# A change to a kernel

A Trainium2 kernel in raw Bass. Each change is traced through the code before it is run; then its result is given, and at the end why.

## The inputs

From the reference program:

~~~python
D_MODEL = 2048
BATCH = 1
SEQ = 256
DEPTH = 2
DEC_BATCH = 8
DEC_SEQ = 4
PAST_LEN = 2048
PAGE_SIZE = 128
N_MIXERS = 2
HEAD_SIZE = 64
N_HEADS = D_MODEL // HEAD_SIZE
DECAY_LORA = max(32, int(round(D_MODEL ** 0.5 * 1.8 / 32)) * 32)
AAA_LORA = max(32, int(round(D_MODEL ** 0.5 * 1.8 / 32)) * 32)
MV_LORA = max(32, int(round(D_MODEL ** 0.5 * 1.3 / 32)) * 32)
GATE_LORA = max(32, int(round(D_MODEL ** 0.8 * 0.6 / 32)) * 32)
GN_EPS = 64e-5
LN_EPS = 1e-5
POOL_WINDOWS = (2, 4, 8, 16)
POOL_GROUPS = len(POOL_WINDOWS)
POOL_GROUP_WIDTH = D_MODEL // POOL_GROUPS
POOL_BUF = max(POOL_WINDOWS) - 1
D_FF = int(math.ceil(8 * D_MODEL / 3 / 256)) * 256
ALPHA = (2 * DEPTH) ** 0.25
BETA = (8 * DEPTH) ** -0.25
N_RWKV = (DEPTH + N_MIXERS - 1) // N_MIXERS
N_POOL = DEPTH // N_MIXERS
kernel_name = "rwkv7_pool_interleaved_deepnorm_step"
_drawn_inputs = setup_inputs
def setup_inputs(seed: int = 0) -> dict:
    key = jax.random.key(seed)
    ks = iter(jax.random.split(key, 40))
    nrm = lambda shape, s: jax.random.normal(next(ks), shape, jnp.float32) * s
    D, H, N = D_MODEL, N_HEADS, HEAD_SIZE
    G, W = POOL_GROUPS, POOL_GROUP_WIDTH
    nv = max(N_RWKV - 1, 1)
    return {
        "x_prompt": nrm((BATCH, SEQ, D), 1.0),
        "x_sample": nrm((DEC_BATCH, DEC_SEQ, D), 1.0),
        "state_wkv": nrm((N_RWKV, DEC_BATCH, H, N, N), 0.3),
        "state_shift": nrm((N_RWKV, DEC_BATCH, D), 1.0),
        "state_pool": nrm((N_POOL, DEC_BATCH, POOL_BUF, D), 1.0),
        "ln_g": 1.0 + nrm((DEPTH, 2, D), 0.05),
        "ln_b": nrm((DEPTH, 2, D), 0.02),
        "rw_mu": jax.random.uniform(next(ks), (N_RWKV, 6, D), jnp.float32),
        "rw_wr": nrm((N_RWKV, D, D), D ** -0.5),
        "rw_wk": nrm((N_RWKV, D, D), D ** -0.5),
        "rw_wv": nrm((N_RWKV, D, D), D ** -0.5),
        "rw_wo": nrm((N_RWKV, D, D), D ** -0.5 * BETA),
        "rw_w0": jax.random.uniform(next(ks), (N_RWKV, D), jnp.float32, -3.0, 1.0),
        "rw_w1": nrm((N_RWKV, D, DECAY_LORA), D ** -0.5),
        "rw_w2": nrm((N_RWKV, DECAY_LORA, D), 0.1 * DECAY_LORA ** -0.5),
        "rw_a0": nrm((N_RWKV, D), 0.1),
        "rw_a1": nrm((N_RWKV, D, AAA_LORA), D ** -0.5),
        "rw_a2": nrm((N_RWKV, AAA_LORA, D), 0.3 * AAA_LORA ** -0.5),
        "rw_v0": nrm((nv, D), 0.1),
        "rw_v1": nrm((nv, D, MV_LORA), D ** -0.5),
        "rw_v2": nrm((nv, MV_LORA, D), 0.3 * MV_LORA ** -0.5),
        "rw_g1": nrm((N_RWKV, D, GATE_LORA), D ** -0.5),
        "rw_g2": nrm((N_RWKV, GATE_LORA, D), GATE_LORA ** -0.5),
        "rw_kk": 0.85 + nrm((N_RWKV, D), 0.05),
        "rw_ka": 1.0 + nrm((N_RWKV, D), 0.05),
        "rw_rk": nrm((N_RWKV, H, N), 0.1),
        "rw_gn_g": 1.0 + nrm((N_RWKV, D), 0.05),
        "rw_gn_b": nrm((N_RWKV, D), 0.02),
        "pool_w": nrm((N_POOL, G, W, W), W ** -0.5 * BETA),
        "pool_scale": 1.0 + nrm((N_POOL, D), 0.1),
        "ffn_w_in": nrm((DEPTH, D, 2 * D_FF), D ** -0.5),
        "ffn_w_down": nrm((DEPTH, D_FF, D), D_FF ** -0.5 * BETA),
    }
def setup_inputs(seed=0):
    import zlib
    import numpy as np
    out = dict(_drawn_inputs(seed))
    spreads = {}
    factors = {'rw_w1': 5.821, 'rw_w2': 5.273, 'rw_kk': 12.206, 'rw_gn_g': 5.953, 'rw_gn_b': 21.806}
    for name, (base, spread) in spreads.items():
        noise = np.random.default_rng([zlib.crc32(name.encode()), seed]).standard_normal(out[name].shape)
        drawn = base * np.exp(spread * noise) if base else spread * noise
        out[name] = jnp.asarray(drawn.astype(out[name].dtype))
    for name, factor in factors.items():
        out[name] = (out[name] * factor).astype(out[name].dtype)
    return out
~~~

## The kernel

This version passes the check below. Parts that the changes do not touch are left out, as marked.

~~~python
from contextlib import ExitStack
import numpy as np
import concourse.bass as bass
from concourse import mybir
F32 = mybir.dt.float32
F32R = mybir.dt.float32r
ACT = mybir.ActivationFunctionType
ALU = mybir.AluOpType
D = 2048
SEQ = 256
NSEQ, NSTEP = 8, 4
NS = NSEQ * NSTEP
T = SEQ + NS
# ... lines 14 to 16 left out
P = 128
KC = D // P
FC = FF // P
HG = FC // 2
HH2 = HG // 2
# ... lines 22 to 25 left out
LN_EPS = 1e-5
GN_EPS = 64e-5
DECAY = -float(np.exp(-0.5))
CH = 64
SLAB = dict(first=4, ffn0=24, pool=176, ffn1=180)
OUT = dict(first=0, o=20, ffn0=36, pool=156, ffn1=172)
FFN_SLABS, FFN_OUTS = 76, 60
# ... lines 33 to 45 left out
MU_ROW = dict(r=0, w=1, k=2, v=3, a=4, g=5)
# ... lines 47 to 84 left out
    def __init__(self, eng, sem, per=0):
        self.eng, self.sem, self.per, self.i, self.n = eng, sem, per, 0, 0
# ... lines 87 to 93 left out
def build(nc, x_prompt, x_sample, state_wkv, state_shift, state_pool, ln_g, ln_b, rw_mu, rw_wr, rw_wk, rw_wv,
# ... lines 95 to 98 left out
    with ctx:
        base = (nc.sbuf_base + 31) // 32 * 32
        place = {}
        def at(name, shape, dt, offset):
            n = 4
            for s in shape[1:]:
                n *= s
            place[name] = (offset, offset + n)
            return nc.alloc_sbuf_tensor_at(name, shape, dt, offset=base + offset)
        def after(name):
            return place[name][1]
        def sem(name):
            return ctx.enter_context(nc.semaphore(name))
        RAW = at("RAW", [P, 4, 2048], F32, 0)
        WH = at("WH", [P, 2, 2048], F32R, after("RAW"))
        WL = at("WL", [P, 2, 2048], F32R, after("WH"))
        X = at("X", [P, KC, T + 1], F32, after("WL"))
        XPS = at("XPS", [P, KC, NS], F32, after("X"))
        PAR = at("PAR", [P, 3 * P], F32, after("XPS"))
        OMU = at("OMU", [P, 96], F32, after("PAR"))
        CP = at("CP", [P, 4 * P], F32, after("OMU"))
        TM = at("TM", [P, 2, T], F32, after("CP"))
        LHH = at("LHH", [P, 4, T], F32R, after("TM"))
        LHL = at("LHL", [P, 4, T], F32R, after("LHH"))
        MH = [None, None]
        ML = [None, None]
        MH[0] = at("MH0", [P, KC, T], F32R, after("LHL"))
        ML[0] = at("ML0", [P, KC, T], F32R, after("MH0"))
        MH[1] = at("MH1", [P, KC, T], F32R, after("ML0"))
# ... lines 128 to 150 left out
        off = [0]
# ... lines 152 to 185 left out
        hid = place["MH1"][0]
        HH = at("HH", [P, HG, T], F32R, hid)
        HL = at("HL", [P, HG, T], F32R, after("HH"))
# ... lines 189 to 194 stand in the diff
        YN = at("YN", [P, KC, NS], F32, after("TR"))
        CI = at("CI", [P, 192], F32, max(after("YN"), after("HL")))
        DP = at("DP", [P, KC, T], F32, after("CI"))
        PAST = at("PAST", [P, D], F32, place["DP"][0])
        assert after("DP") <= after("XX")
        YROW = at("YROW", [P, 3, D], F32, place["LNS"][1])
        assert after("YROW") <= after("XX")
        PS = [ctx.enter_context(nc.psum_tensor(f"PS{i}", [P, 512], F32)) for i in range(8)]
        SUM = at("SUM", [P, T], F32, place["LHH"][0])
        IDN = CP[:, 0:P]
        AVG = CP[:, P:2 * P]
        HEADS = CP[:, 2 * P:3 * P]
        HEADAVG = CP[:, 3 * P:4 * P]
        cm = [0]
# ... lines 209 to 230 left out
        def par(name, c):
            return PAR[:, bass.ds(PCOL[name] + c, 1)]
# ... lines 233 to 248 left out
        out_free = sem("out_free")
# ... lines 250 to 276 left out
        final_stores = sem("final_stores")
# ... lines 278 to 356 left out
        def evicted(n):
            kind, at = OUTPUTS[n]
            return {"gate": (yg_ready, at + 1), "early": (early_ready, at + 1),
                    "late": (out_free, 4 + OUT["o"] + at + 1)}[kind]
        OUTPUTS = [("gate", c) for c in range(12)] + [("early", m) for m in range(KC)] + [("gate", c) for c in range(12, 16)]
# ... lines 362 to 370 stand in the diff
            sp.dma_start(CP[:, :], c_perm).then_inc(const_in, 16)
            for b in range(4):
                cols = slice(b * 512, (b + 1) * 512)
                sp.dma_start(XROW[:, b, 0:2, :], x_prompt[0][:, cols].rearrange("(a p) n -> p a n", p=P))\
# ... lines 375 to 377 left out
                sp.dma_start(XROW[NS:NS + NSEQ, b, 2, :], state_shift[0][:, cols]).then_inc(xrow_in[b], 16)
            def slab(s, slot, dst, src):
                sp.wait_ge(lo_ready, s + 1)
                sp.dma_start(dst, src).then_inc(raw_landed[slot], 16)
            for n, name in enumerate(FIRST):
# ... lines 383 to 390 left out
                if n == 3:
                    sp.wait_ge(x_ready, KC)
                    sp.dma_start(XKEEP, X[:, :, 1:T + 1]).then_inc(xkept, 16)
            sp.wait_ge(mt_ready, 5 * KC)
            def fetch(p):
                for j in range(PIECES):
                    slot = j % 3
                    sp.wait_ge(pc_lo, p * PIECES + (j + 1))
                    cs = bass.ds(p * P, P)
# ... lines 400 to 417 left out
            for e, (kind, m, a) in enumerate(UNITS):
# ... lines 419 to 426 left out
                if e == len(UNITS) - 1:
                    sp.wait_ge(wkv_done, 2)
# ... lines 429 to 432 left out
            def ffn(layer):
                w_down = ffn_w_down[layer]
                for g in range(2):
# ... lines 436 to 439 left out
                    with sp.Fori(0, KC // 2) as i:
                        for j in range(4):
                            r0 = (g * HG + (j % 2) * HH2) * P
                            slab(s + 2 * HG + 4 * i + j, j,
                                 RAW[:, j, 0:HH2 * P].rearrange("p (k m) -> p k m", k=HH2),
                                 w_down[r0:r0 + HH2 * P, bass.ds((2 * i + j // 2) * P, P)]
                                 .rearrange("(k p) m -> p k m", p=P))
            ffn(0)
            for j in range(4):
# ... lines 449 to 456 stand in the diff
            for j in range(4):
                pool.sem_inc(raw_landed[j], 16)
            pool.sem_inc(hi_ready, SLAB["first"])
            pool.sem_inc(lo_ready, SLAB["first"] + 4)
            pool.sem_inc(slab_used, SLAB["first"] + 2)
            pool.sem_inc(out_free, 4)
# ... lines 463 to 508 left out
            pool.wait_ge(slab_used, 2 + SLAB["ffn0"])
# ... lines 510 to 515 left out
                    results(z, i, True)
            for z in pairs:
                results(z, KC // 2 - 1, False)
# ... lines 519 to 549 stand in the diff
                pe.matmul(out, wh, xh, start=first, stop=False)
                pe.matmul(out, wh, xl, start=False, stop=False)
                return pe.matmul(out, wl, xh, start=False, stop=last)
            def take_slab(s):
                pe.wait_ge(lo_ready, s + 5)
            def take_bank(o):
                pe.wait_ge(out_free, o + 1)
# ... lines 557 to 609 left out
            def pair(z, p, i, part, done):
# ... lines 611 to 622 left out
                if part == DENSE:
                    def ready(steps, step, turn=0):
# ... lines 625 to 676 left out
                if part == FRONT:
# ... lines 678 to 707 left out
                    for t in range(2):
                        for h in range(2):
                            for r in range(2):
                                cs = slice(t * P + r * CH, t * P + (r + 1) * CH)
# ... lines 712 to 730 left out
                for lv in LEVELS[part]:
# ... lines 732 to 739 left out
                    if lv == 1:
                        for h in range(2):
                            pe.matmul(PA[lo32(h), 128:128 + HN], z.SM[hi32(h), 0:NS], z.TS[hi32(h), 2, :],
                                      start=True, stop=True)
                        for h in range(2):
                            ins = pe.matmul(PA[hr[h], 192:192 + NS], z.TS[lo32(h), 0, :], z.STT[lo32(h), :],
# ... lines 746 to 753 stand in the diff
                        await_step(z.dve, "uvx", i)
                        for h in range(2):
# ... lines 756 to 846 left out
            def units():
# ... lines 848 to 854 left out
                for e, (kind, m, a) in enumerate(UNITS):
                    pe.wait_ge(pc_lo, 3 + ALL + e + 1)
                    slot = e % SLOTS
                    if kind == "gate":
                        for c in range(2):
                            take_output(n)
                            for k in range(2):
                                cs = slice((2 * k + c) * P, (2 * k + c + 1) * P)
# ... lines 863 to 883 left out
            turns("pe", pair, out)
            for _ in out:
# ... lines 886 to 895 stand in the diff
                    for c in range(KC):
                        g = c // 4
# ... lines 898 to 908 stand in the diff
                    o0 = OUT[f"ffn{layer}"] + g * FFN_OUTS
                    def up(j, k):
                        return three(PS[j][:, 0:T], WH[:, j % 2, k * P:(k + 1) * P], WL[:, j % 2, k * P:(k + 1) * P],
                                     MH[0][:, k, :], ML[0][:, k, :], k == 0, k == KC - 1)
# ... lines 913 to 918 left out
                    if g == 0:
                        take_slab(s0 + 1)
                        take_bank(o0 + 1)
                        for k in range(KC):
                            pe.wait_ge(ln["lo"], HALVED[lnk] + k + 1)
# ... lines 924 to 932 left out
                    s1, o1 = s0 + 2 * HG, o0 + 2 * HG
                    hidden_before = 2 + (2 * layer + g) * HG
                    pe.wait_ge(hl_ready, hidden_before + HH2)
                    def outputs(i, js):
                        for j in js:
                            c = 4 * i + j // 2
                            take_slab(s1 + 8 * i + j)
                            if j % 2 == 0:
                                take_bank(o1 + c)
                            for k in range(HH2):
                                kk = (j % 2) * HH2 + k
                                if kk == HG - 1 and isinstance(i, int):
                                    pe.wait_ge(hl_ready, hidden_before + HG)
                                ins = three(PS[j // 2][:, 0:T], WH[:, j % 2, k * P:(k + 1) * P],
# ... lines 947 to 971 stand in the diff
                take_slab(SLAB["pool"] + j)
                for m in range(4):
                    o = OUT["pool"] + 4 * j + m
                    take_bank(o)
                    for k in range(4):
                        c = k * 512 + m * P
# ... lines 978 to 997 stand in the diff
        def _(act):
            def hi(q, j, s, n=2048, rows=P):
                act.wait_ge(raw_landed[j], 16 * (q + 1))
                act.wait_ge(slab_used, s + 1)
                act.activation(WH[0:rows, j % 2, 0:n], RAW[0:rows, j, 0:n], ACT.Copy).then_inc(hi_ready, 1)
            def mix_hi(name, c):
# ... lines 1004 to 1008 left out
                act.activation(MH[m][:, c, :], mixed, ACT.Copy).then_inc(mixhi_ready, 1)
            for c in range(KC):
                act.wait_ge(x_turned, c + 1)
                act.activation(X[:, c, 1:T + 1], PS[c % 6][:, 0:T], ACT.Copy).then_inc(x_ready, 1)
            act.wait_ge(omu_ready, 1)
            widths = [KC * DL if name in ("w", "a") else 2048 for name in FIRST]
            def first_hi(n):
                s = SLAB["first"] + n
                if n == 2:
                    act.wait_ge(raw_landed[s % 4], 16 * (s // 4 + 1))
                    act.activation(RH[:, :], RAW[:, s % 4, :], ACT.Copy).then_inc(hi_ready, 1)
                    return
                hi(s // 4, s % 4, s, widths[n])
            def low_rank(j, n, rows, f):
                act.wait_ge(slab_used, SLAB["first"] + 2 + n + 1)
# ... lines 1024 to 1078 left out
                        act.wait_ge(z.ndve.sem, z.ndve.value("cen", done))
                        z.nact.done(act.activation(z.YT, one(R, chunk(z, done)), ACT.Square), "sq")
                    if step == "var":
                        act.wait_ge(z.npe.sem, z.npe.value("var", done))
                        z.nact.done(act.activation(z.YT, PC[:, 0:T], ACT.Copy, bias=GN_EPS), "var")
                    if step == "sd":
                        act.wait_ge(z.nact.sem, z.nact.value("var", done))
# ... lines 1086 to 1188 left out
            def last_mix(c):
                if c % 4 == 0:
                    act.wait_ge(*place_given("v", c))
                act.activation(MIXV[:, c, :], X[:, c, 1:T + 1], ACT.Copy,
                               scale=OMU[:, MU_ROW["v"] * KC + c:MU_ROW["v"] * KC + c + 1]).then_inc(tm_ready, 1)
# ... lines 1194 to 1207 left out
            def units():
                unit_hi(2)
                n = 0
                for e in range(len(UNITS) + 1):
                    unit_hi(e + AHEAD)
                    if e:
                        kind, m, a = UNITS[e - 1]
                        if kind == "gate":
                            for c in range(2 * m, 2 * m + 2):
                                act.wait_ge(yg_ready, c + 1)
                                act.activation(MH[0][:, c, :], R[:, c, :], ACT.Copy).then_inc(ygh_ready, 1)
                        if kind == "early" and a == EARLY - 1:
                            act.wait_ge(pc_used, 3 + ALL + e)
                            act.activation(OP[:, m, :], (D0, D1)[m % 2][:, 0:T], ACT.Copy).then_inc(early_ready, 1)
# ... lines 1222 to 1224 left out
            for _ in out:
                pass
# ... lines 1227 to 1249 stand in the diff
                    s0 = SLAB[f"ffn{layer}"] + g * FFN_SLABS
                    o0 = OUT[f"ffn{layer}"] + g * FFN_OUTS
                    def up(i, last):
                        for j in range(4):
                            hi(s0 // 4 + i + (j + 2) // 4, (j + 2) % 4, s0 + 4 * i + j + 2,
                               HH2 * P if last and j >= 2 else 2048)
                            if j % 2:
# ... lines 1257 to 1261 left out
                                act.activation(TM[:, b, :], PS[j - 1][:, 0:T], ACT.Sigmoid).then_inc(sg_ready, 1)
                                act.wait_ge(hid_ready, n + 1)
                                act.activation(HH[:, bass.ds(hc, 1), :].rearrange("p a t -> p (a t)"), TM[:, b, :],
                                               ACT.Copy).then_inc(hh_ready, 1)
                    with act.Fori(0, HG // 2 - 1) as i:
# ... lines 1267 to 1283 stand in the diff
                act.activation(MH[0][:, gs, :], DP[:, gs, :], ACT.Copy).then_inc(pl["hi"], 1)
            def pool_alpha(g):
                xs = X[:, 4 * g:4 * g + 4, 1:T + 1]
                act.wait_ge(pl["trT"], g + 1)
                act.activation(xs, xs, ACT.Copy, scale=ALPHA).then_inc(pl["alpha"], 1)
# ... lines 1289 to 1292 left out
            for q in range(4):
                act.wait_ge(pl["trT"], q + 1)
                act.activation(TR[:, q * 512:(q + 1) * 512], PS[(7, 5)[q % 2]][0:48, :], ACT.Copy).then_inc(tr_ready, 1)
            pool_hi(1)
            pool_alpha(1)
            act.wait_ge(tr_ready, 4)
# ... lines 1299 to 1303 left out
            pool_hi(3)
            pool_slab(3)
# ... lines 1306 to 1315 stand in the diff
                dve.wait_ge(hi_ready, s + 1)
                dve.tensor_tensor(WL[0:rows, j % 2, 0:n], RAW[0:rows, j, 0:n], WH[0:rows, j % 2, 0:n].bitcast(F32),
                                  ALU.subtract).then_inc(lo_ready, 1)
            def mix(name, c):
                row = MU_ROW[name] * KC + c
                if MIX[name] * KC + c >= 2:
                    dve.wait_ge(mixlo_ready, MIX[name] * KC + c - 1)
                dve.scalar_tensor_tensor(out=TM[:, c % 2, :], in0=XX[:, c, :], scalar=PAR[:, row:row + 1],
                                         in1=X[:, c, 1:T + 1], op0=ALU.mult, op1=ALU.add).then_inc(mt_ready, 1)
# ... lines 1325 to 1330 left out
            dve.memset(X[:, :, 0:1], 0.0).then_inc(edge_ready, 1)
            dve.wait_ge(edge_ready, 1)
            for c in range(KC):
# ... lines 1334 to 1339 left out
                if c % 4 == 3:
                    cs = slice(c - 3, c + 1)
# ... lines 1342 to 1424 left out
                        dve.wait_ge(z.npe.sem, z.npe.value("mean", done))
                        dve.wait_ge(z.dve.sem, z.dve.value("yout", done))
                        z.ndve.done(dve.tensor_tensor(y, y, PB[:, 0:T], ALU.subtract), "cen")
                    if step == "rest":
                        dve.wait_ge(z.nact.sem, z.nact.value("sd", done))
# ... lines 1430 to 1432 left out
                        z.ndve.done(dve.tensor_tensor(y, y, z.BON, ALU.add), "done")
# ... lines 1434 to 1459 left out
                    link(dve.tensor_tensor_scan(z.CS[:, :], NOTSTART, z.SG, 0.0, ALU.mult, ALU.add), "cs")
# ... lines 1461 to 1590 left out
            def units():
# ... lines 1592 to 1596 left out
                for e in range(len(UNITS) + 2):
# ... lines 1598 to 1602 left out
                    if 0 < e <= len(UNITS):
# ... lines 1604 to 1607 left out
                                dve.wait_ge(z.ndve.sem, z.ndve.value("done", c // 2))
# ... lines 1609 to 1614 left out
                        if kind == "late":
                            dve.wait_ge(pc_used, 3 + ALL + e)
                            dve.tensor_tensor(X[:, m, 1:T + 1], X[:, m, 1:T + 1], (D0, D1)[m % 2][:, 0:T], ALU.add)\
                               .then_inc(out_free, 1)
                    unit_lo(e + AHEAD)
                    b = e - (len(UNITS) - KC)
                    if 0 <= b < 4:
                        cs = slice(4 * b, 4 * b + 4)
# ... lines 1623 to 1625 left out
                        dve.scalar_tensor_tensor(out=X[:, cs, 1:T + 1], in0=X[:, cs, 1:T + 1], scalar=ALPHA,
                                                 in1=OP[:, cs, :], op0=ALU.mult, op1=ALU.add).then_inc(added, 1)
# ... lines 1628 to 1632 left out
                dve.wait_ge(z.ndve.sem, z.ndve.value("done", KC // 2 - 1))
            dve.sem_inc(wkv_done, 1)
            for _ in out:
# ... lines 1636 to 1664 stand in the diff
                    scaled(c + 3)
# ... lines 1666 to 1671 stand in the diff
                    o0 = OUT[f"ffn{layer}"] + g * FFN_OUTS
                    def up(i, last):
                        for j in range(4):
                            lo(s0 + 4 * i + j + 2, (j + 2) % 4, HH2 * P if last and j >= 2 else 2048)
                            if j % 2:
# ... lines 1677 to 1686 left out
                                dve.sem_inc(out_free, 2)
# ... lines 1688 to 1693 left out
                    s1, o1 = s0 + 2 * HG, o0 + 2 * HG
                    def down(i, j):
                        c = 4 * i + j // 2
                        dve.wait_ge(slab_used, s1 + 8 * i + j + 3)
                        if g == 0:
                            ins = dve.scalar_tensor_tensor(out=xcur(c), in0=xcur(c), scalar=ALPHA,
                                                           in1=PS[j // 2][:, 0:T], op0=ALU.mult, op1=ALU.add)
                        else:
                            ins = dve.tensor_tensor(xcur(c), xcur(c), PS[j // 2][:, 0:T], ALU.add)
                        ins.then_inc(out_free, 1)
                    with dve.Fori(0, KC // 4 - 1) as i:
                        for j in range(8):
                            if j % 2:
                                down(i, j)
# ... lines 1708 to 1717 stand in the diff
            def before_pool():
# ... lines 1719 to 1732 stand in the diff
            link(dve.tensor_copy(YT4[:, :, :, 0], new.rearrange("p c (b t) -> p c b t", t=NSTEP)[:, :, :, 0]))
            for t in (2, 3):
                dve.tensor_tensor(YT4[:, 4:KC, :, t], YT4[:, 4:KC, :, t], YT4[:, 4:KC, :, t - 2], ALU.add)\
# ... lines 1736 to 1740 left out
            def low(g):
                gs = slice(4 * g, 4 * g + 4)
                dve.wait_ge(pl["hi"], g + 1)
# ... lines 1744 to 1759 left out
            def outputs(j):
                dve.wait_ge(pl["alpha"], j + 1)
                for m in range(4):
                    n = 4 * j + m
                    dve.wait_ge(row_ready, n + 1)
                    dve.scalar_tensor_tensor(out=X[:, n, 1:T + 1], in0=PS[m][:, 0:T], scalar=par("scale", n),
                                             in1=X[:, n, 1:T + 1], op0=ALU.mult, op1=ALU.add).then_inc(out_free, 1)
# ... lines 1767 to 1783 left out
            outputs(2)
            lo(SLAB["pool"] + 4, 0)
            outputs(3)
# ... lines 1787 to 1801 stand in the diff
_OUTS = [(1, SEQ, D), (NSEQ, NSTEP, D), (1, 1, H, HN, HN), (1, 1, D), (1, 1, BUF, D), (1, NSEQ, H, HN, HN),
         (1, NSEQ, D), (1, NSEQ, BUF, D)]
# ... lines 1804 to 1819 left out
~~~

## The check

Each version is built for the chip and then run in the instruction-level simulator with its race detector on. The run must end, and the outputs must be finite and agree with the reference within bounds. A version can fail by a data race, a semaphore race, a deadlock, NaN or inf, wrong values, a read of memory that it has not written, or a refusal by the build. The simulator fills memory that was never written with NaN and refuses most reads of bytes that still belong to an earlier tile.

## Change 1, to the kernel above

~~~diff
--- before.py
+++ after.py
@@ -189,6 +189,8 @@
         assert after("HL") <= after("XX")
         SQ = at("SQ", [P, KC, T], F32, hid)
         LNS = at("LNS", [P, 2, T], F32, after("SQ"))
+        SQS = at("SQS", [P, KC, T], F32, place["MH0"][0])
+        CMS = at("CMS", [P, 4, T], F32, place["ML0"][0])
         EP = [at("EP0", [P, KC, BUF + SEQ], F32, hid)]
         EP.append(at("EP1", [P, KC, BUF + SEQ], F32, after("LNS")))
         TR = at("TR", [48, D], F32, after("EP1"))
@@ -362,9 +364,19 @@
         OUTPUTS += [("late", m) for m in range(KC)]
         ln = {n: sem("ln_" + n) for n in ("x", "mean", "cen", "sq", "var", "sd", "rstd", "scaled", "done", "lo", "sum")}
         HALVED = {0: 0, 2: KC}
+        st = {n: sem("st_" + n) for n in ("x", "c", "cm", "fix", "shift", "sq", "tree", "all", "mean", "off", "cen", "d2", "var",
+                                          "v", "sd", "rstd", "z", "done", "done2")}
+        LAST_OUT = {1: 4 + OUT["ffn0"] + 2 * FFN_OUTS - KC, 3: 4 + OUT["ffn1"] + 2 * FFN_OUTS - KC}
         pl = {n: sem("pool_" + n) for n in ("pastT", "ext", "d", "hi", "lo", "trT", "self", "alpha")}
         tr_stored = sem("tr_stored")
         yt = {n: sem("yt_" + n) for n in ("T", "free")}
+        past_in, inv_in, tr_ready = sem("past_in"), sem("inv_in"), sem("tr_ready")
+        yrow_dve, yrow_act = sem("yrow_dve"), sem("yrow_act")
+        YACT = [4, 5, 6, 8, 10]
+        YDVE = [z for z in range(12) if z not in YACT]
+        YBANK = [0, 1, 2, 3, 6, 7]
+        def turned_out(z):
+            return (yrow_act, YACT.index(z) + 1) if z in YACT else (yrow_dve, YDVE.index(z) + 1)
         block = ctx.enter_context(nc.Block())
         @block.sync
         def _(sp):
@@ -449,8 +461,16 @@
                 slab(SLAB["pool"] + j, j, RAW[:, j, :].rearrange("p (k m) -> p k m", k=4),
                      pool_w[0, j].rearrange("(k p) m -> p k m", p=P))
             ffn(1)
-        past_in, inv_in, tr_ready = sem("past_in"), sem("inv_in"), sem("tr_ready")
-        yrow_ready = sem("yrow_ready")
+            for q in range(4):
+                cs = slice(q * 512, (q + 1) * 512)
+                for z in (3 * q, 3 * q + 1):
+                    sp.wait_ge(*turned_out(z))
+                sp.dma_start(y_prompt[0].rearrange("(a p) d -> p a d", p=P)[:, :, cs], YROW[:, 0:2, cs])\
+                  .then_inc(final_stores, 16)
+                sp.wait_ge(*turned_out(3 * q + 2))
+                sp.dma_start(y_sample.rearrange("b t d -> (b t) d")[:, cs], YROW[0:NS, 2, cs])\
+                  .then_inc(final_stores, 16)
+            sp.wait_ge(final_stores, 16 * 8)
         @block.gpsimd
         def _(pool):
             pool.sem_inc(x_bank_free, 6)
@@ -519,31 +539,35 @@
             pool.sem_inc(wkv_done, 1)
             pool.wait_ge(wkv_done, 2)
             pool.dma_start(X[:, :, 1:T + 1], XKEEP).then_inc(xback, 16)
-            def sums(k, n, ready, at):
+            def sums(ready, at):
                 for c in range(KC):
                     pool.wait_ge(ready, at + c + 1)
                     if c == 0:
-                        if k:
-                            pool.wait_ge(ln["mean"], k)
                         ins = pool.tensor_copy(SUM[:, :], X[:, 0, 1:T + 1])
                     else:
-                        pool.wait_ge(ln["x"], KC * n + c)
+                        pool.wait_ge(ln["x"], c)
                         ins = pool.tensor_tensor(SUM[:, :], SUM[:, :], X[:, c, 1:T + 1], ALU.add)
                     ins.then_inc(ln["x"], 1)
-            sums(0, 0, out_free, 4 + OUT["o"])
+            def shifted_sums(k):
+                n = k // 2
+                for c in range(KC - 1):
+                    pool.wait_ge(out_free, LAST_OUT[k] + c + 1)
+                    if c == 0:
+                        pool.wait_ge(ln["mean"] if n == 0 else st["mean"], 1)
+                        ins = pool.tensor_copy(SUM[:, :], X[:, 0, 1:T + 1])
+                    else:
+                        pool.wait_ge(st["x"], 15 * n + c)
+                        if c == 12:
+                            pool.wait_ge(st["fix"], n + 1)
+                            pool.wait_ge(st["shift"], 4 * n + 4)
+                        ins = pool.tensor_tensor(SUM[:, :], SUM[:, :], X[:, c, 1:T + 1], ALU.add)
+                    ins.then_inc(st["x"], 1)
+            sums(out_free, 4 + OUT["o"])
             pool.dma_start(PAST[0:NSEQ * BUF, :], state_pool[0].rearrange("b t d -> (b t) d")).then_inc(past_in, 16)
             pool.dma_start(CI[:, :], c_inv).then_inc(inv_in, 16)
-            sums(1, 1, out_free, 4 + OUT["ffn0"] + 2 * FFN_OUTS - KC)
+            shifted_sums(1)
             pool.wait_ge(stores, 16 * 3)
-            sums(3, 2, out_free, 4 + OUT["ffn1"] + 2 * FFN_OUTS - KC)
-            for q in range(4):
-                cs = slice(q * 512, (q + 1) * 512)
-                pool.wait_ge(yrow_ready, 3 * q + 3)
-                pool.dma_start(y_prompt[0].rearrange("(a p) d -> p a d", p=P)[:, :, cs], YROW[:, 0:2, cs])\
-                    .then_inc(final_stores, 16)
-                pool.dma_start(y_sample.rearrange("b t d -> (b t) d")[:, cs], YROW[0:NS, 2, cs])\
-                    .then_inc(final_stores, 16)
-            pool.wait_ge(final_stores, 16 * 8)
+            shifted_sums(3)
         @block.tensor
         def _(pe):
             def three(out, wh, wl, xh, xl, first, last):
@@ -746,8 +770,8 @@
                                             start=True, stop=True)
                     if lv == 2:
                         await_step(z.act, "qt", i)
-                        for h in range(2):
-                            for b in range(NSEQ):
+                        for b in range(NSEQ):
+                            for h in range(2):
                                 ins = pe.matmul(PA[hr[h], 320 + b * 8:320 + (b + 1) * 8], z.S0T[hr[h], b, :], z.WR[hr[h], b, :],
                                                 start=True, stop=True)
                     if lv == 3:
@@ -886,10 +910,25 @@
                 pass
             def layer_norm(k):
                 if k == 2:
-                    mean_of(3)
+                    mean_of(range(13, KC))
                 else:
-                    pe.wait_ge(ln["x"], KC * (k + 1 if k < 2 else k))
+                    pe.wait_ge(ln["x"], KC)
                     pe.matmul(PS[4][:, 0:T], AVG, SUM[:, :], start=True, stop=True).then_inc(ln["mean"], 1)
+                for q in range(4):
+                    pe.wait_ge(ln["sq"], 4 * (k // 2) + q + 1)
+                    for c in range(4 * q, 4 * q + 4):
+                        ins = pe.matmul(PS[5][:, 0:T], AVG, SQ[:, c, :], start=c == 0, stop=c == KC - 1)
+                ins.then_inc(ln["var"], 1)
+            def shifted_norm(k):
+                n = k // 2
+                pe.wait_ge(st["x"], 15 * n + 15)
+                pe.matmul(PS[4][:, 0:T], AVG, SUM[:, :], start=True, stop=False)
+                pe.wait_ge(st["all"], n + 1)
+                pe.matmul(PS[5][:, 0:T], AVG, SQS[:, 0, :], start=True, stop=False)
+                pe.wait_ge(out_free, LAST_OUT[k] + KC)
+                pe.matmul(PS[4][:, 0:T], AVG, X[:, KC - 1, 1:T + 1], start=False, stop=True).then_inc(st["mean"], 1)
+                pe.wait_ge(st["sq"], 6 * n + 6)
+                pe.matmul(PS[5][:, 0:T], AVG, SQS[:, KC - 1, :], start=False, stop=True).then_inc(st["var"], 1)
                 if k == 1:
                     pe.wait_ge(past_in, 16)
                     pe.wait_ge(inv_in, 16)
@@ -898,11 +937,6 @@
                         ins = pe.matmul(PS[6][:, c * NS:(c + 1) * NS], PAST[0:NSEQ * BUF, c * P:(c + 1) * P],
                                         CI[0:NSEQ * BUF, 64 + g * NS:64 + (g + 1) * NS], start=True, stop=True)
                     ins.then_inc(pl["pastT"], 1)
-                for q in range(4):
-                    pe.wait_ge(ln["sq"], 4 * k + q + 1)
-                    for c in range(4 * q, 4 * q + 4):
-                        ins = pe.matmul(PS[5][:, 0:T], AVG, SQ[:, c, :], start=c == 0, stop=c == KC - 1)
-                ins.then_inc(ln["var"], 1)
             def ffn(layer, lnk):
                 for g in range(2):
                     s0 = SLAB[f"ffn{layer}"] + g * FFN_SLABS
@@ -947,25 +981,31 @@
                                             WL[:, j % 2, k * P:(k + 1) * P], HH[:, kk, :], HL[:, kk, :],
                                             kk == 0, kk == HG - 1)
                             ins.then_inc(slab_used, 1)
+                            if g == 1 and isinstance(i, int) and i > 0 and j == 0:
+                                pe.wait_ge(st["x"], 15 * layer + 12)
+                                pe.matmul(PS[4][:, 0:T], AVG, SUM[:, :], start=True, stop=True).then_inc(st["c"], 1)
                     outputs(0, range(8))
-                    with pe.Fori(1, KC // 4) as i:
+                    with pe.Fori(1, KC // 4 - g) as i:
                         outputs(i, range(8))
+                    if g == 1:
+                        outputs(KC // 4 - 1, range(8))
             layer_norm(0)
             ffn(0, 0)
-            layer_norm(1)
-            pe.wait_ge(ln["done"], 2 * KC)
+            shifted_norm(1)
+            pe.wait_ge(st["done"], 14)
+            pe.wait_ge(st["done2"], 2)
             for q in range(4):
                 if q >= 2:
                     pe.wait_ge(tr_ready, q - 1)
                 for c in range(4):
                     ins = pe.transpose(PS[(7, 5)[q % 2]][0:48, c * P:(c + 1) * P], X[:, 4 * q + c, T + 1 - 48:T + 1], IDN)
                 ins.then_inc(pl["trT"], 1)
-            def mean_of(j):
-                for n in range(4 * j, 4 * j + 4):
+            def mean_of(chunks):
+                for n in chunks:
                     pe.wait_ge(out_free, 4 + OUT["pool"] + n + 1)
                     ins = pe.matmul(PS[4][:, 0:T], AVG, X[:, n, 1:T + 1], start=n == 0, stop=n == KC - 1)
-                if j == 3:
-                    ins.then_inc(ln["mean"], 1)
+                    if n == KC - 1:
+                        ins.then_inc(ln["mean"], 1)
             pe.wait_ge(out_free, OUT["pool"] + 4)
             for j in range(4):
                 pe.wait_ge(pl["lo"], j + 1)
@@ -978,20 +1018,24 @@
                         ins = three(PS[m][:, 0:T], WH[:, j % 2, c:c + P], WL[:, j % 2, c:c + P],
                                     MH[0][:, 4 * j + k, :], ML[0][:, 4 * j + k, :], k == 0, k == 3)
                     ins.then_inc(row_ready, 1)
+                    if j == 3:
+                        mean_of(((8, 9), (10, 11), (), (12,))[m])
                 pe.drain().then_inc(slab_used, 1)
-                if j:
-                    mean_of(j - 1)
+                if j in (1, 2):
+                    mean_of(range(4 * j - 4, 4 * j))
             layer_norm(2)
             ffn(1, 2)
-            layer_norm(3)
+            shifted_norm(3)
             for q in range(4):
-                pe.wait_ge(ln["done"], 3 * KC + 4 * q + 4)
+                pe.wait_ge(st["done"], 14 + min(4 * q + 4, 14))
+                if q == 3:
+                    pe.wait_ge(st["done2"], 4)
                 for a, n in enumerate((P, P, NS)):
                     z = 3 * q + a
-                    if z >= 2:
-                        pe.wait_ge(yrow_ready, z - 1)
+                    if z >= 6:
+                        pe.wait_ge(*turned_out(z - 6))
                     for c in range(4):
-                        ins = pe.transpose(PS[6 + z % 2][0:n, c * P:(c + 1) * P],
+                        ins = pe.transpose(PS[YBANK[z % 6]][0:n, c * P:(c + 1) * P],
                                            X[:, 4 * q + c, 1 + a * P:1 + a * P + n], IDN)
                     ins.then_inc(yt["T"], 1)
         @block.scalar
@@ -1227,23 +1271,22 @@
             q = SLAB["ffn0"] // 4
             hi(q, 0, SLAB["ffn0"])
             hi(q, 1, SLAB["ffn0"] + 1)
-            def layer_norm(k, halves):
+            def layer_norm(k):
                 for q in range(4):
-                    act.wait_ge(ln["cen"], 4 * k + q + 1)
+                    act.wait_ge(ln["cen"], 4 * (k // 2) + q + 1)
                     if q == 0:
                         act.activation(LNS[:, 1, 0:1], IDN[:, 0:1], ACT.Sqrt)
                     act.activation(SQ[:, 4 * q:4 * q + 4, :], X[:, 4 * q:4 * q + 4, 1:T + 1], ACT.Square)\
                        .then_inc(ln["sq"], 1)
-                act.wait_ge(ln["var"], k + 1)
+                act.wait_ge(ln["var"], k // 2 + 1)
                 act.activation(LNS[:, 0, :], PS[5][:, 0:T], ACT.Copy, bias=LN_EPS).then_inc(ln["sd"], 1)
-                act.wait_ge(ln["sd"], 2 * k + 1)
+                act.wait_ge(ln["sd"], 2 * (k // 2) + 1)
                 act.activation(LNS[:, 0, :], LNS[:, 0, :], ACT.Sqrt).then_inc(ln["sd"], 1)
                 with act.Fori(0, KC) as c:
-                    act.wait_ge(ln["scaled"], k * KC + c + 1)
+                    act.wait_ge(ln["scaled"], k // 2 * KC + c + 1)
                     xc = X[:, bass.ds(c, 1), 1:T + 1].rearrange("p a t -> p (a t)")
-                    if halves:
-                        act.activation(MH[0][:, bass.ds(c, 1), :].rearrange("p a t -> p (a t)"), xc, ACT.Identity,
-                                       bias=par("ln_b", k * KC + c))
+                    act.activation(MH[0][:, bass.ds(c, 1), :].rearrange("p a t -> p (a t)"), xc, ACT.Identity,
+                                   bias=par("ln_b", k * KC + c))
                     act.activation(xc, xc, ACT.Identity, bias=par("ln_b", k * KC + c)).then_inc(ln["done"], 1)
             def ffn(layer, n_after):
                 for g in range(2):
@@ -1267,17 +1310,60 @@
                         up(i, False)
                     up(HG // 2 - 1, True)
                     s1 = s0 + 2 * HG
-                    with act.Fori(0, KC // 2 - 1) as i:
+                    with act.Fori(0, KC // 2 - 1 - g) as i:
                         for j in range(4):
                             hi(s1 // 4 + i + (j + 2) // 4, (j + 2) % 4, s1 + 4 * i + j + 2, HH2 * P)
+                    if g == 1:
+                        shifted_down(layer, s1)
+                        continue
                     for j in range(4):
                         i = KC // 2 - 1
-                        if j >= 2 and g == 1 and n_after == 0:
-                            continue
                         hi(s1 // 4 + i + (j + 2) // 4, (j + 2) % 4, s1 + 4 * i + j + 2, HH2 * P if j < 2 else 2048)
-            layer_norm(0, True)
+            def squares(a, b):
+                act.activation(SQS[:, a:b, :], X[:, a:b, 1:T + 1], ACT.Square).then_inc(st["sq"], 1)
+            def shifted_down(n, s1):
+                def next_hi(j):
+                    hi((s1 + j) // 4, j % 4, s1 + j, HH2 * P if j < 32 else 2048)
+                act.activation(CMS[:, 2, 0:1], IDN[:, 0:1], ACT.Sqrt)
+                next_hi(26)
+                act.wait_ge(st["c"], n + 1)
+                act.activation(CMS[:, 0, :], PS[4][:, 0:T], ACT.Copy, scale=4.0 / 3.0).then_inc(st["cm"], 1)
+                next_hi(27)
+                next_hi(28)
+                act.wait_ge(st["shift"], 4 * n + 1)
+                squares(0, 4)
+                next_hi(29)
+                act.wait_ge(st["shift"], 4 * n + 2)
+                squares(4, 8)
+                next_hi(30)
+                act.wait_ge(st["shift"], 4 * n + 3)
+                squares(8, 12)
+                next_hi(31)
+                act.wait_ge(st["shift"], 4 * n + 4)
+                squares(12, 14)
+                act.wait_ge(out_free, LAST_OUT[2 * n + 1] + 15)
+                squares(14, 15)
+                if n == 0:
+                    next_hi(32)
+            def shifted_norm(k):
+                n = k // 2
+                act.wait_ge(out_free, LAST_OUT[k] + KC)
+                squares(15, 16)
+                act.wait_ge(st["mean"], n + 1)
+                act.activation(CMS[:, 0, :], PS[4][:, 0:T], ACT.Copy).then_inc(st["off"], 1)
+                act.wait_ge(st["off"], n + 1)
+                act.activation(CMS[:, 2, :], CMS[:, 0, :], ACT.Square).then_inc(st["d2"], 1)
+                act.wait_ge(st["v"], n + 1)
+                act.activation(CMS[:, 1, :], CMS[:, 1, :], ACT.Sqrt).then_inc(st["sd"], 1)
+                if k == 1:
+                    hi(SLAB["pool"] // 4, 1, SLAB["pool"] + 1)
+                for c in range(14):
+                    act.wait_ge(st["z"], 4 * n + c // 4 + 1)
+                    act.activation(X[:, c, 1:T + 1], X[:, c, 1:T + 1], ACT.Identity, scale=par("ln_g", k * KC + c),
+                                   bias=par("ln_b", k * KC + c)).then_inc(st["done"], 1)
+            layer_norm(0)
             ffn(0, 2048)
-            layer_norm(1, False)
+            shifted_norm(1)
             def pool_hi(g):
                 gs = slice(4 * g, 4 * g + 4)
                 act.wait_ge(pl["d"], g + 1)
@@ -1306,10 +1392,16 @@
             pool_alpha(3)
             pool_slab(4)
             pool_slab(5)
-            layer_norm(2, True)
+            layer_norm(2)
             ffn(1, 0)
-            layer_norm(3, False)
+            shifted_norm(3)
             act.wait_ge(tr_stored, 32)
+            for z in YACT:
+                q, a = z // 3, z % 3
+                n = (P, P, NS)[a]
+                act.wait_ge(yt["T"], z + 1)
+                act.activation(YROW[0:n, a, q * 512:(q + 1) * 512], PS[YBANK[z % 6]][0:n, :], ACT.Copy)\
+                   .then_inc(yrow_act, 1)
         @block.vector
         def _(dve):
             def lo(s, j, n=2048, rows=P):
@@ -1636,29 +1728,25 @@
                 pass
             def xcur(c):
                 return X[:, bass.ds(c, 1), 1:T + 1].rearrange("p a t -> p (a t)")
-            def layer_norm(k, halves, beside=None):
-                dve.wait_ge(ln["mean"], k + 1)
+            def layer_norm(k, beside):
+                n = k // 2
+                dve.wait_ge(ln["mean"], n + 1)
                 for q in range(4):
                     xs = X[:, 4 * q:4 * q + 4, 1:T + 1]
                     dve.tensor_tensor(xs, xs, PS[4][:, 0:T].unsqueeze(1).broadcast_to([P, 4, T]), ALU.subtract)\
                        .then_inc(ln["cen"], 1)
-                if beside is not None:
-                    beside()
-                dve.wait_ge(ln["sd"], 2 * k + 2)
+                beside()
+                dve.wait_ge(ln["sd"], 2 * n + 2)
                 dve.reciprocal(LNS[:, 1, :], LNS[:, 0, :]).then_inc(ln["rstd"], 1)
-                dve.wait_ge(ln["rstd"], k + 1)
-                dve.wait_ge(ln["cen"], 4 * k + 4)
+                dve.wait_ge(ln["rstd"], n + 1)
+                dve.wait_ge(ln["cen"], 4 * n + 4)
                 def scaled(c):
                     dve.scalar_tensor_tensor(out=xcur(c), in0=xcur(c), scalar=par("ln_g", k * KC + c),
                                              in1=LNS[:, 1, :], op0=ALU.mult, op1=ALU.mult).then_inc(ln["scaled"], 1)
                 def low(c):
-                    dve.wait_ge(ln["done"], k * KC + c + 1)
+                    dve.wait_ge(ln["done"], n * KC + c + 1)
                     dve.tensor_tensor(one(ML[0], c), xcur(c), one(MH[0], c).bitcast(F32), ALU.subtract)\
                        .then_inc(ln["lo"], 1)
-                if not halves:
-                    with dve.Fori(0, KC) as c:
-                        scaled(c)
-                    return
                 for c in range(3):
                     scaled(c)
                 with dve.Fori(0, KC - 3) as c:
@@ -1666,6 +1754,51 @@
                     low(c)
                 for c in range(KC - 3, KC):
                     low(c)
+            def four(q):
+                return X[:, 4 * q:4 * q + 4, 1:T + 1]
+            def every(row):
+                return row.unsqueeze(1).broadcast_to([P, 4, T])
+            def shift(n, q):
+                if q == 0:
+                    dve.wait_ge(st["cm"], n + 1)
+                    dve.scalar_tensor_tensor(out=SUM[:, :], in0=CMS[:, 0, :], scalar=-12.0, in1=SUM[:, :], op0=ALU.mult,
+                                             op1=ALU.add).then_inc(st["fix"], 1)
+                if q == 3:
+                    dve.wait_ge(out_free, LAST_OUT[2 * n + 1] + 14)
+                dve.tensor_tensor(four(q), four(q), every(CMS[:, 0, :]), ALU.subtract).then_inc(st["shift"], 1)
+            def gather(n, step, squared, a, b, size):
+                dve.wait_ge(st["sq"], 6 * n + squared)
+                if step:
+                    dve.wait_ge(st["tree"], 5 * n + step)
+                dve.tensor_tensor(SQS[:, a:a + size, :], SQS[:, a:a + size, :], SQS[:, b:b + size, :], ALU.add)\
+                   .then_inc(st["all"] if step == 5 else st["tree"], 1)
+            def shifted_norm(k):
+                n = k // 2
+                def centred(q):
+                    dve.tensor_tensor(four(q), four(q), every(CMS[:, 0, :]), ALU.subtract).then_inc(st["cen"], 1)
+                def scaled(q):
+                    dve.wait_ge(st["cen"], 4 * n + q + 1)
+                    dve.tensor_tensor(four(q), four(q), every(CMS[:, 3, :]), ALU.mult).then_inc(st["z"], 1)
+                dve.wait_ge(st["off"], n + 1)
+                centred(0)
+                dve.wait_ge(st["d2"], n + 1)
+                dve.wait_ge(st["var"], n + 1)
+                dve.scalar_tensor_tensor(out=CMS[:, 1, :], in0=PS[5][:, 0:T], scalar=LN_EPS, in1=CMS[:, 2, :], op0=ALU.add,
+                                         op1=ALU.subtract).then_inc(st["v"], 1)
+                centred(1)
+                dve.wait_ge(st["sd"], n + 1)
+                dve.reciprocal(CMS[:, 3, :], CMS[:, 1, :]).then_inc(st["rstd"], 1)
+                dve.wait_ge(st["rstd"], n + 1)
+                scaled(0)
+                scaled(1)
+                centred(2)
+                centred(3)
+                scaled(2)
+                scaled(3)
+                dve.wait_ge(st["z"], 4 * n + 4)
+                for c in (14, 15):
+                    dve.tensor_scalar(xcur(c), xcur(c), par("ln_g", k * KC + c), par("ln_b", k * KC + c), ALU.mult, ALU.add)\
+                       .then_inc(st["done2"], 1)
             def ffn(layer, n_after):
                 for g in range(2):
                     s0 = SLAB[f"ffn{layer}"] + g * FFN_SLABS
@@ -1708,10 +1841,25 @@
                             lo(s1 + 8 * i + j + 2, (j + 2) % 4, HH2 * P)
                     for j in range(8):
                         i = KC // 4 - 1
-                        if j % 2:
+                        if g == 1 and j == 5:
+                            dve.wait_ge(st["shift"], 4 * layer + 4)
+                        if j % 2 and (j < 7 or g == 0):
                             down(i, j)
+                        if g == 1 and j == 6:
+                            gather(layer, 3, 4, 0, 12, 2)
+                            gather(layer, 4, 4, 0, 1, 1)
+                            gather(layer, 5, 5, 0, 14, 1)
                         if not (j >= 6 and g == 1 and n_after == 0) and not (j == 7 and g == 1):
                             lo(s1 + 8 * i + j + 2, (j + 2) % 4, HH2 * P if j < 6 else 2048)
+                        if g == 1 and j in (1, 2, 3, 4):
+                            shift(layer, j - 1)
+                        if g == 1 and j == 4:
+                            gather(layer, 0, 2, 0, 4, 4)
+                        if g == 1 and j == 5:
+                            gather(layer, 1, 3, 0, 8, 4)
+                            gather(layer, 2, 3, 0, 2, 2)
+                    if g == 1:
+                        down(KC // 4 - 1, 7)
             def first_slabs():
                 lo(SLAB["ffn0"], 0)
                 lo(SLAB["ffn0"] + 1, 1)
@@ -1719,14 +1867,16 @@
                 lo(SLAB["pool"] + 1, 1)
                 dve.memset(EP[1][:, :, 0:BUF], 0.0)
                 dve.memset(X[:, :, 0:1], 0.0).then_inc(pl["ext"], 1)
-            layer_norm(0, True, first_slabs)
+            layer_norm(0, first_slabs)
             ffn(0, 2048)
-            layer_norm(1, False, before_pool)
+            shifted_norm(1)
+            before_pool()
             link = Chain(dve, pl["self"])
             dve.wait_ge(pl["ext"], 1)
             dve.wait_ge(pl["pastT"], 1)
             dve.wait_ge(inv_in, 16)
-            dve.wait_ge(ln["done"], 2 * KC)
+            dve.wait_ge(st["done"], 14)
+            dve.wait_ge(st["done2"], 2)
             new = X[:, :, SEQ + 1:T + 1]
             YT4 = YN[:, :, :].rearrange("p c (b t) -> p c b t", t=NSTEP)
             link(dve.tensor_tensor(YN[:, :, 1:NS], new[:, :, 1:NS], new[:, :, 0:NS - 1], ALU.add))
@@ -1787,15 +1937,15 @@
             def after_pool():
                 lo(SLAB["pool"] + 5, 1)
             dve.wait_ge(out_free, 4 + OUT["pool"] + KC)
-            layer_norm(2, True, after_pool)
+            layer_norm(2, after_pool)
             dve.wait_ge(tr_stored, 32)
             ffn(1, 0)
-            layer_norm(3, False)
-            for q in range(4):
-                for a, n in enumerate((P, P, NS)):
-                    z = 3 * q + a
-                    dve.wait_ge(yt["T"], z + 1)
-                    dve.tensor_copy(YROW[0:n, a, q * 512:(q + 1) * 512], PS[6 + z % 2][0:n, :]).then_inc(yrow_ready, 1)
+            shifted_norm(3)
+            for z in YDVE:
+                q, a = z // 3, z % 3
+                n = (P, P, NS)[a]
+                dve.wait_ge(yt["T"], z + 1)
+                dve.tensor_copy(YROW[0:n, a, q * 512:(q + 1) * 512], PS[YBANK[z % 6]][0:n, :]).then_inc(yrow_dve, 1)
 _INS = ["x_prompt", "x_sample", "state_wkv", "state_shift", "state_pool", "ln_g", "ln_b", "rw_mu", "rw_wr", "rw_wk",
         "rw_wv", "rw_wo", "rw_w0", "rw_w1", "rw_w2", "rw_a0", "rw_a1", "rw_a2", "rw_g1", "rw_g2", "rw_kk", "rw_ka",
         "rw_rk", "rw_gn_g", "rw_gn_b", "pool_w", "pool_scale", "ffn_w_in", "ffn_w_down"]
~~~

### Trace

1. Hunks in order.
- Allocation: `SQS` over `MH0`, `CMS` over `ML0`, both F32 on bytes that `MH[0]`/`ML[0]` hold as F32R.
- Semaphores: 19 `st_*`, `yrow_dve`, `yrow_act`; `LAST_OUT`, `YACT`, `YDVE`, `YBANK`.
- SP takes over the final stores from Pool.
- Pool: `sums` for norm 0, `shifted_sums` on `SUM`, `st["x"]`.
- PE: two loops swapped at `lv == 2` (PA columns 320 up, row groups `hr[h]`).
- PE: `layer_norm`, `shifted_norm` (PS4, PS5, PS6), a partial mean into PS4 inside `outputs`, `mean_of` by chunk, output transposes over six banks.
- ACT: `shifted_down`, `shifted_norm`, five `YROW` copies.
- DVE: `shift`, `gather`, `shifted_norm`, a new tail of `ffn`, seven `YROW` copies.

2. Constants. `FFN_SLABS = 76 = 2*HG + 32` gives HG = 22. `LAST_OUT[1] = 4+36+120-16 = 144`, `LAST_OUT[3] = 4+172+120-16 = 280`. These equal the removed `sums` arguments. Chunk c is final when `out_free >= LAST_OUT + c + 1`.

3. Counts. `st["x"]` gets 15 per norm, `shift` 4, `sq` 6, `tree` 5 (steps 0 to 4), `done` 14, `done2` 2. For k = 2, `ln["sq"]` waits 5..8, `ln["mean"]` 2, `ln["done"]` 17..32, which matches two plain norms. `ln["x"]` reaches 16 once and is waited at `KC`.

4. Can the FFN tail deadlock? Slabs are numbered from s1. DVE order at i = 3: lo26; down(c12), lo27, shift0; lo28, shift1; down(c13), lo29, shift2; lo30, shift3, gather0; down(c14), lo31, gathers 1 and 2; gathers 3 to 5, lo32 (layer 0 only); down(c15). shift0 needs `cm`, which needs `st["c"]`. PE issues that after slab 24 once `st["x"] >= 12`, which needs chunks 0..11 from the DVE loop. down(c12) needs slab 25, which follows that matmul and needs only lo25 from the loop. ACT's order is hi26, cm, hi27, hi28, sq(0,4), hi29, sq(4,8), hi30, sq(8,12), hi31, sq(12,14), sq(14,15). hi28 needs slab 26 used, hence lo26; hi31 needs slab 29 used, hence lo29. Each `shift` that ACT waits on precedes, in DVE order, the `lo` that needs ACT's next `hi`. No cycle. The ACT loop of 6 trips ends at slab 25, so hi26 continues it.

5. Arithmetic. cm = (4/3)·AVG·SUM(0..11). The fix subtracts 12·cm from `SUM`, and Pool adds chunks 12..14 after `fix` and `shift >= 4n+4`. shift3 subtracts cm from chunks 12..15, with 14 and 15 not yet added to. The later `down` adds PSUM on top, so the shift survives; the ALPHA scaling was done at g = 0. `dve.wait_ge(st["shift"], 4*layer+4)` at j = 5 orders those adds after shift3. The tree gives: 0:4 += 4:8, += 8:12; 0:2 += 2:4, += 12:14; 0 += 1, += 14. Chunk 15 goes through PE. Variance is E[x²] + eps − mean². The values are right.

6. Does `shift` overwrite X while Pool still reads it? Pool's read of chunks 0..11 precedes `st["x"] >= 12`, then `st["c"]`, `cm` and DVE's wait. The fix to `SUM` follows PE's read of it along the same chain. shifts 1 and 2 come after that wait in DVE's queue, and the downs of chunks 0..11 are covered through Pool's `out_free` waits. shift3 waits `LAST_OUT + 14` for chunk 13. Chunks 14 and 15 were last written at g = 0, which earlier `take_bank` chains cover. `centred(0)` waits `off`, after `mean`, after `st["x"] >= 15` and after ACT's `squares(15, 16)` in queue order. That square's completion reaches DVE through `var`, waited before `centred(3)`. Chunks 0..3 squares are covered by the gathers' `sq` waits.

7. Is `CMS[:, 0]` rewritten under a reader? ACT's second write waits `mean`, which follows Pool's wait on `shift >= 4n+4` and `fix`. The dummy Sqrt into `CMS[:, 2, 0:1]` has no increment of its own. The removed-style dummy into `LNS[:, 1, 0:1]` is covered by later ACT increments, and ACT's queue is strict FIFO per the Trainium skill, "PSUM — Partial Sum Buffer". The `Square` into `CMS[:, 2]` waits `off`, a later ACT increment, which closes it.

8. Aliases. The dummy into `ML0` bytes follows hi of slab 25, which waited `slab_used` past every up matmul reading `ML[0]`. The first write to each `SQS` chunk is ACT's `squares`, before the gathers and the PE read. The next `MH[0]` writes (`pool_hi`) follow `st["z"]`, thus `var`. `low(g)` writes `ML[0]` after `pl["hi"]`, and DVE has waited `z >= 4n+4`.

9. PSUM. PS4: the `mean` group's `start=True` follows `st["x"] >= 15`, after `fix`, after ACT's read. PS5: at k = 1 ACT's read is covered by `sd`, at k = 3 likewise. The `trT` transposes into PS5 wait `done`, after DVE's `v` read. In norm 2, PS5 follows `tr_ready`-ordered ACT copies through `sq`. `mean_of` order is 0..3, 4..7, (8,9), (10,11), 12, 13..15, all waited on `out_free`; chunk 12 waits a DVE add that needs `row_ready` only for m = 0. Output banks: z and z−6 share a bank and `turned_out(z - 6)` is waited. PS0..3 are free after `out_free >= 296`. One engine reads each bank per turn.

10. The `pastT` matmuls now come after `var`. They read `PAST` and `CI` after `past_in`/`inv_in` as before. `before_pool` moves after `shifted_norm(1)`: `lo(pool+1, 1)` needs ACT's hi of slab 177, issued after `sd`, which needs slab 175 used. The memset of `EP[1]` lies over `HH`/`HL` bytes, free since `var` follows all down matmuls. `YROW` lies beyond `LNS`, over `EP1`/`TR`/`HL`; both writers waited `tr_stored`. Layer 1 formerly produced no slabs past 31, and `next_hi(32)` is limited to n = 0.

11. The swap at `lv == 2`. Both h write columns `320 + b*8` of bank PA, from row groups `hr[0]` and `hr[1]`, into output partitions `hr[h]`. Row tiles now alternate each matmul. The Trainium skill, same page, warns that different row tiles must not write one bank × quadrant at once. The outputs sit in `hr[0]` and `hr[1]`, the two heads' own partition ranges, so the quadrants differ. The definition of `hr` is left out. Each matmul is a single `start=True, stop=True` group, so cleared bits cost nothing. The last `ins` is still the last issued, and matmuls complete in order.

12. Operands. `scalar_tensor_tensor` has one PSUM input; `tensor_scalar` has two F32 pointer scalars; PE reads `SQS` as F32 against F32 `AVG`. The change adds 20 semaphores net; the existing total is left out, so the limit cannot be checked. SP waits `final_stores` for 128, eight DMAs of 16, the full count only.

13. Weighing. No printed line gives a certain fault. Counts agree, no cycle appears and the arithmetic is exact. What remains is the semaphore total, the F32 aliases over F32R tiles, and same-engine orderings in the DVE tail. The riskiest new access is shift3 on chunks 14 and 15 ahead of their `down`, closed by `dve.wait_ge(st["shift"], 4 * layer + 4)`. The forecast is a pass, with a data race as the next most likely outcome.

Verdict before the run: it passes the check (chance of passing: 62 in 100).

### Result

The version passed the check.

## Why change 1 passed

A near version failed with a data race:

~~~text
PsumBankConflict: PSUM bank conflict (core 0): Activation READ(PS4) and the earlier DVE READ(PS4) both use PSUM bank 4, partitions 0-31, and nothing orders them: the earlier instruction is DVE instruction #1950 and engine Activation is only synchronized with DVE instructions through #1949.
Prior Instruction I-20977 : DVE TensorTensor wait:S[st_mean]>=1 out=[dt.float32@X_52_set+1:[[4624, 128], [289, 4], [1, 288]]] in=[dt.float32@X_52_set+1:[[4624, 128], [289, 4], [1, 288]], dt.float32@PS4_set:[[512, 128], [0, 4], [1, 288]]] op=AluOpType.subtract  update:S[st_cen]++1
[cut]
~~~

From that version to this one:

~~~diff
--- before.py
+++ after.py
@@ -191,5 +191,5 @@
         LNS = at("LNS", [P, 2, T], F32, after("SQ"))
         SQS = at("SQS", [P, KC, T], F32, place["MH0"][0])
-        CMS = at("CMS", [P, 3, T], F32, place["ML0"][0])
+        CMS = at("CMS", [P, 4, T], F32, place["ML0"][0])
         EP = [at("EP0", [P, KC, BUF + SEQ], F32, hid)]
         EP.append(at("EP1", [P, KC, BUF + SEQ], F32, after("LNS")))
@@ -365,5 +365,5 @@
         ln = {n: sem("ln_" + n) for n in ("x", "mean", "cen", "sq", "var", "sd", "rstd", "scaled", "done", "lo", "sum")}
         HALVED = {0: 0, 2: KC}
-        st = {n: sem("st_" + n) for n in ("x", "c", "cm", "fix", "shift", "sq", "tree", "all", "mean", "cen", "d2", "var",
+        st = {n: sem("st_" + n) for n in ("x", "c", "cm", "fix", "shift", "sq", "tree", "all", "mean", "off", "cen", "d2", "var",
                                           "v", "sd", "rstd", "z", "done", "done2")}
         LAST_OUT = {1: 4 + OUT["ffn0"] + 2 * FFN_OUTS - KC, 3: 4 + OUT["ffn1"] + 2 * FFN_OUTS - KC}
@@ -1351,5 +1351,7 @@
                 squares(15, 16)
                 act.wait_ge(st["mean"], n + 1)
-                act.activation(CMS[:, 2, :], PS[4][:, 0:T], ACT.Square).then_inc(st["d2"], 1)
+                act.activation(CMS[:, 0, :], PS[4][:, 0:T], ACT.Copy).then_inc(st["off"], 1)
+                act.wait_ge(st["off"], n + 1)
+                act.activation(CMS[:, 2, :], CMS[:, 0, :], ACT.Square).then_inc(st["d2"], 1)
                 act.wait_ge(st["v"], n + 1)
                 act.activation(CMS[:, 1, :], CMS[:, 1, :], ACT.Sqrt).then_inc(st["sd"], 1)
@@ -1774,9 +1776,9 @@
                 n = k // 2
                 def centred(q):
-                    dve.tensor_tensor(four(q), four(q), every(PS[4][:, 0:T]), ALU.subtract).then_inc(st["cen"], 1)
+                    dve.tensor_tensor(four(q), four(q), every(CMS[:, 0, :]), ALU.subtract).then_inc(st["cen"], 1)
                 def scaled(q):
                     dve.wait_ge(st["cen"], 4 * n + q + 1)
-                    dve.tensor_tensor(four(q), four(q), every(CMS[:, 0, :]), ALU.mult).then_inc(st["z"], 1)
-                dve.wait_ge(st["mean"], n + 1)
+                    dve.tensor_tensor(four(q), four(q), every(CMS[:, 3, :]), ALU.mult).then_inc(st["z"], 1)
+                dve.wait_ge(st["off"], n + 1)
                 centred(0)
                 dve.wait_ge(st["d2"], n + 1)
@@ -1786,5 +1788,5 @@
                 centred(1)
                 dve.wait_ge(st["sd"], n + 1)
-                dve.reciprocal(CMS[:, 0, :], CMS[:, 1, :]).then_inc(st["rstd"], 1)
+                dve.reciprocal(CMS[:, 3, :], CMS[:, 1, :]).then_inc(st["rstd"], 1)
                 dve.wait_ge(st["rstd"], n + 1)
                 scaled(0)
~~~

The most fragile place is the mean in PS4 during `shifted_norm`. Two engines need it: ACT to square it and DVE to centre X. The Trainium skill, "PSUM — Partial Sum Buffer", states that two engines on one bank × quadrant at once collide, reads against reads included.

In the near version both engines waited only on `st["mean"]`. ACT then ran `Square` on `PS[4][:, 0:T]` while DVE's `centred(0)` read `every(PS[4][:, 0:T])`. The message names that pair: I-20977, a DVE subtract with `wait:S[st_mean]>=1` and `update:S[st_cen]++1`, against an Activation read of bank 4. Message and skill page agree.

This version leaves ACT as the only reader of PS4 in that norm: `act.activation(CMS[:, 0, :], PS[4][:, 0:T], ACT.Copy).then_inc(st["off"], 1)`. DVE waits on `st["off"]` and subtracts the SBUF copy, and ACT waits on `st["off"]` before squaring it. Row 0 now holds the mean until `centred(3)`, which is issued after the reciprocal. The reciprocal therefore moves to `CMS[:, 3, :]`, and `CMS` grows to four rows.

The plain `layer_norm` still reads PS4 on DVE. It is safe because ACT squares X there, after `ln["cen"]`, and does not read that bank. Behaviour on the chip: not run.

The trace in hindsight. Steps 6 and 7 covered `CMS[:, 0]` and `off`, and step 9 covered PS4, but none tested PS4 for two readers. Step 9's "One engine reads each bank per turn" concerned the output banks, and step 13 named shift3 as the riskiest access instead.

Step 8, "DVE has waited `z >= 4n+4`", is a sufficient guard: `CMS[:, 0:4]` lies over `ML[0]` chunks 0..3, its last reader, `scaled(3)`, increments `st["z"]`, and the waits on `st["done"]` 14 and `st["done2"]` 2 also precede `low`. Step 10, "Layer 1 formerly produced no slabs past 31", holds.

Steps 11 (`hr`) and 12 (semaphore total) rested on left-out lines. The run settles the total, the F32 aliases and the DVE orderings for the check only.

To carry over. When a change makes ScalarE and VectorE both consume one matmul result, list every reader of that PSUM bank × quadrant and confirm that each pair on two different engines is ordered, as by a semaphore, since two engines' reads also collide. If one engine copies the value to SBUF instead, check that the row is not overwritten before its last reader.
